# A change to a kernel

A Trainium2 kernel in raw Bass. Each change is traced through the code before it is run; then its result is given, and at the end why.

## The inputs

From the reference program:

~~~python
D_MODEL = 1024
BATCH = 1
SEQ = 256
DEPTH = 2
HEAD_DIM = 64
H_A = 8
KV_RANK = 128
H_IDX = 8
D_IDX = 64
TOPK_MAX = 256
H_B = 8
Q_BLOCK = 128
N_BUCKETS = 32
T5_MAX_DIST = 128
G_C = 8
CHUNK = 128
C_WIDTH = G_C * HEAD_DIM
G_D = 8
D_WIDTH = G_D * HEAD_DIM
CONV_W = 3
D_FF = 2816
N_EVEN = (DEPTH + 1) // 2
N_ODD = DEPTH // 2
ALPHA = (2.0 * DEPTH) ** 0.25
BETA = (8.0 * DEPTH) ** -0.25
LN_EPS = 1e-5
EVEN_WIDTHS = (H_A * HEAD_DIM, KV_RANK, H_IDX * D_IDX, D_IDX, H_IDX,
               H_B * HEAD_DIM, H_B * HEAD_DIM, H_B * HEAD_DIM, H_B)
ODD_WIDTHS = (C_WIDTH, C_WIDTH, D_WIDTH, D_WIDTH, D_WIDTH)
EVEN_PROJ = sum(EVEN_WIDTHS)
ODD_PROJ = sum(ODD_WIDTHS)
EVEN_MIX = H_A * HEAD_DIM + H_B * HEAD_DIM
ODD_MIX = C_WIDTH + D_WIDTH
F32 = jnp.float32
N_MIXERS = 4
GRID_W = 64
MEM_LEN = 256
NORM_EPS = 1e-6
ATT_HEADS = 16
ATT_KV_HEADS = 4
ATT_HEAD_DIM = D_MODEL // ATT_HEADS
ATT_Q_W = ATT_HEADS * ATT_HEAD_DIM
ATT_KV_W = ATT_KV_HEADS * ATT_HEAD_DIM
WINDOW = 128
def setup_inputs(seed=0):
    out = dict(first_inputs(seed))
    for name, value in second_inputs(seed + 1).items():
        if name != "x":
            out[name + "_2"] = value
    return out
def setup_inputs(seed=0):
    import zlib
    import numpy as np
    out = dict(_drawn_inputs(seed))
    spreads = {}
    factors = {'od_sgu_g': 25.086,
     'a_sink_2': 8.0,
     'b_lb_logits_2': 8.0,
     'ffn_conv_b_2': 3.322,
     'od_sgu_b': 2.695}
    for name, (base, spread) in spreads.items():
        noise = np.random.default_rng([zlib.crc32(name.encode()), seed]).standard_normal(out[name].shape)
        drawn = base * np.exp(spread * noise) if base else spread * noise
        out[name] = jnp.asarray(drawn.astype(out[name].dtype))
    for name, factor in factors.items():
        out[name] = (out[name] * factor).astype(out[name].dtype)
    return out
~~~

## The kernel

This version passes the check below. Parts that the changes do not touch are left out, as marked.

~~~python
from contextlib import ExitStack
import numpy as np
import concourse.bass as bass
from concourse import mybir
F32 = mybir.dt.float32
F32R = mybir.dt.float32r
BF16 = mybir.dt.bfloat16
I32 = mybir.dt.int32
ALU = mybir.AluOpType
ACT = mybir.ActivationFunctionType
AX = mybir.AxisListType
ALPHA = 4.0 ** 0.25
# ... lines 13 to 16 left out
NRAW = 3
NSPLIT = 3
ARENA = 14270
def schedule():
    s, first, fills = [], {}, []
    def add(name, n, w=2048, at=0, ends=None, key=None):
        first[key or name] = len(s)
        ends = ends or [1] * n
        s.extend((name, at + i, w, ends[i]) for i in range(n))
    def ffn(k, kind, layer):
        up, down = ("up1", "down1") if kind == 1 else ("up2", "down2")
        first["ffn", k] = len(s)
# ... lines 29 to 53 left out
    add("wa_q", 3, at=1, key="wa_p")
# ... lines 55 to 61 left out
    add("hg_v", 3, at=1, ends=[1, 1, 2], key="hg_w")
    add("hg_t", 16)
    add("hg_o", 2, at=4)
# ... lines 65 to 68 left out
    return s, first, fills
SCHED, FIRST, FILL = schedule()
# ... lines 71 to 96 left out
CC = {}
# ... lines 98 to 103 left out
PC = {}
# ... lines 105 to 112 left out
        self.sem, self.n = sem, 0
# ... lines 114 to 116 left out
class Arena:
    def __init__(self, ar):
        self.ar, self.at = ar, 0
    def __call__(self, n):
        a = self.at
        self.at += n
        assert self.at <= ARENA, self.at
# ... lines 124 to 130 left out
def program(nc, T, out):
    with ExitStack() as ctx:
        pe, ve, ac, po, sp = nc.tensor, nc.vector, nc.scalar, nc.gpsimd, nc.sync
# ... lines 134 to 139 left out
        raw = [sb(f"raw{i}", [128, 2048]) for i in range(NRAW)]
        whi = [sb(f"whi{i}", [128, 2048], F32R) for i in range(NSPLIT)]
        wlo = [sb(f"wlo{i}", [128, 2048], F32R) for i in range(NSPLIT)]
        XS = sb("XS", [128, 8, 512], F32R)
        MS = sb("MS", [128, 12, 512], F32R)
        xn = sb("xn", [128, 2, 1024])
# ... lines 146 to 155 left out
        bank = [ctx.enter_context(nc.psum_tensor(f"ps{i}", [128, 512], F32)) for i in range(8)]
# ... lines 157 to 177 left out
        d_out = sem("d_out")
        w_land = [sem(f"w_land{r}") for r in range(NRAW)]
        d_w0, w_hi0, w_lo0 = sem("d_w0"), sem("w_hi0"), sem("w_lo0")
        w_hi, w_lo_p, w_lo_v, w_done = sem("w_hi"), sem("w_lo_p"), sem("w_lo_v"), sem("w_done")
        dv, aa, pp = mark("dv"), mark("aa"), mark("pp")
# ... lines 183 to 185 left out
        x_tp, x_hi, x_lo = mark("x_tp"), mark("x_hi"), mark("x_lo")
        cb_in = mark("cb_in")
        half = mark("half")
        nv, nr, ly, tp = mark("nv"), mark("nr"), mark("ly"), mark("tp")
        xh, xs0, xs1, xr, sq = mark("xh"), mark("xs0"), mark("xs1"), mark("xr"), mark("sq")
        g_tp, g_cp = mark("g_tp"), mark("g_cp")
        ms_hi, ms_lo = mark("ms_hi"), mark("ms_lo")
        a_sc, a_mx, a_ex, a_nm, a_tn, a_va = (mark("a_" + k) for k in ("sc", "mx", "ex", "nm", "tn", "va"))
        a_pt = [mark("a_pt0"), mark("a_pt1")]
        def load(m):
            name, i, w, _ = SCHED[m]
            o = m - NRAW
            if o >= 0:
                if o not in PLACE:
                    sp.wait_ge(w_done, DONE[o])
                else:
                    if POOLT[o]:
                        sp.wait_ge(w_lo_p, LOP[o])
                    if not POOLT[o] or SHARED[o]:
                        sp.wait_ge(w_lo_v, LOV[o])
            if m == 0:
                sp.dma_start(raw[0][:, 0:1024], T[name][i][:, 0:1024]).then_inc(d_w0, 16)
                sp.dma_start(raw[0][:, 1024:2048], T[name][i][:, 1024:2048]).then_inc(w_land[0], 16)
                return
            sp.dma_start(raw[m % NRAW][:, 0:w], T[name][i]).then_inc(w_land[m % NRAW], 16)
        def landed(engine, m):
            engine.wait_ge(w_land[m % NRAW], 16 * (m // NRAW + 1))
        def parts_of(m):
            return whi[PLACE[m] % NSPLIT], wlo[PLACE[m] % NSPLIT]
        def high_part(m):
            if m in PLACE:
# ... lines 217 to 223 stand in the diff
                landed(ac, m)
                if p >= NSPLIT:
                    ac.wait_ge(w_done, DONE[SPLIT[p - NSPLIT]])
                ac.activation(parts_of(m)[0][:, 0:w], raw[m % NRAW][:, 0:w], ACT.Copy).then_inc(w_hi)
        def low_part_pool(m):
            if m in PLACE and POOLT[m]:
                r, (hi, lo), w = raw[m % NRAW], parts_of(m), SCHED[m][2]
                po.wait_ge(w_hi, PLACE[m] + 1)
                for a in range(0, w // 2 if SHARED[m] else w, 512):
                    c = slice(a, a + 512)
                    ins = po.tensor_tensor(lo[:, c], r[:, c], hi[:, c].bitcast(F32), ALU.subtract)
                ins.then_inc(w_lo_p)
        def low_part_dve(m):
            if m in PLACE and (not POOLT[m] or SHARED[m]):
# ... lines 238 to 244 stand in the diff
                    return
                ve.wait_ge(w_hi, PLACE[m] + 1)
                c = slice(w // 2 if SHARED[m] else 0, w)
                ve.tensor_tensor(lo[:, c], r[:, c], hi[:, c].bitcast(F32), ALU.subtract).then_inc(w_lo_v)
        ahead = {"act": 0, "pool": 0, "dve": 0, "sp": 0}
        def act_weights(m):
            while ahead["act"] <= min(m, NTILE - 1):
                high_part(ahead["act"])
                ahead["act"] += 1
        def pool_weights(m):
            while ahead["pool"] <= min(m, NTILE - 1):
                low_part_pool(ahead["pool"])
                ahead["pool"] += 1
        def dve_weights(m):
            while ahead["dve"] <= min(m, NTILE - 1):
                low_part_dve(ahead["dve"])
                ahead["dve"] += 1
        def sp_weights(m):
            while ahead["sp"] <= min(m, NTILE - 1):
                load(ahead["sp"])
                ahead["sp"] += 1
        def weights(m):
            if POOLT[m]:
                pe.wait_ge(w_lo_p, LOP[m])
            if not POOLT[m] or SHARED[m]:
                pe.wait_ge(w_lo_v, LOV[m])
# ... lines 271 to 285 stand in the diff
                    c = slice(1024 * i + 128 * k, 1024 * i + 128 * k + 128)
                    pe.matmul(d, hi[:, c], S[:, k, 0:256], start=(k == 0), stop=False)
                    pe.matmul(d, hi[:, c], S[:, k, 256:512], start=False, stop=False)
# ... lines 289 to 294 stand in the diff
            times = SCHED[tiles[-1]][3]
            got = [(i,) + parts_of(m) for i, m in enumerate(tiles)]
            seen = -1
            whole = list(range((n + 511) // 512))
            for tt in range(2):
                if times < 4:
                    parts = [(got, whole)]
                elif tt == 0:
                    parts = [(got[:-1], whole), (got[-1:], [0]), (got[-1:], [1])]
                else:
                    parts = [(got, [0]), (got, [1])]
                for some, hs in parts:
                    for i, hi, lo in some:
                        if i > seen:
                            weights(tiles[i])
                            seen = i
                        for j in range(per):
                            k = ks[i * per + j]
                            ready(k, tt)
                            sh = S[:, k, 128 * tt:128 * tt + 128]
                            sl = S[:, k, 256 + 128 * tt:384 + 128 * tt]
                            begin = first and i == 0 and j == 0
                            end = last and i == len(got) - 1 and j == per - 1
                            for p, (x, w) in enumerate(((sh, hi), (sh, lo), (sl, hi))):
                                for h in hs:
                                    ins = pe.matmul(accs[tt][h][:, 0:c], x, w[:, n * j + c * h:n * j + c * h + c],
                                                    start=(begin and p == 0), stop=(end and p == 2))
                    if times == 4 and len(hs) == 1:
                        ins.then_inc(w_done)
                if times == 2 or (times == 1 and tt == 1):
                    ins.then_inc(w_done)
        def output(m0, K, ready):
            n = K // 2
            for i in range(n - 2):
                accumulate([m0 + i], MS, [2 * i, 2 * i + 1], 1024, accs, ready, i == 0, False)
            accumulate([m0 + n - 2, m0 + n - 1], MS, list(range(K - 4, K)), 1024, accs, ready, False, True)
        def ms_ready(base, place=lambda k: k):
            return lambda k, tt: pe.wait_ge(ms_lo.sem, base + place(k) + 1)
        def xs_both(n):
            def ready(k):
                if k % 4 == 0:
                    pe.wait_ge(xs0.sem, 2 * n + k // 4 + 1)
                    pe.wait_ge(xs1.sem, 2 * n + k // 4 + 1)
            return ready
        def xs_half(n):
            return lambda k, tt: pe.wait_ge((xs1 if tt else xs0).sem, 2 * n + (2 if tt else k // 4 + 1))
        def no_wait(k, tt=0):
            return None
        def ms_high(chunk, src):
            ac.activation(MS[:, chunk, 0:256], src, ACT.Copy).then_inc(ms_hi.up())
        def ms_low(chunk, src):
            ve.wait_ge(ms_hi.sem, ms_lo.n + 1)
            ve.tensor_tensor(MS[:, chunk, 256:512], src, MS[:, chunk, 0:256].bitcast(F32),
                             ALU.subtract).then_inc(ms_lo.up())
# ... lines 349 to 356 stand in the diff
        def newton(dst, src, scale, eps, between=lambda: None):
            n = src.shape[1]
            a, b, y = nw[:, 0:n], nw[:, 16:16 + n], dst
            ve.tensor_scalar(a, src, scale, eps, ALU.mult, ALU.add).then_inc(dv.up())
            ve.wait_ge(dv.sem, dv.n)
            ve.tensor_scalar(y.bitcast(I32), a.bitcast(I32), -0.5, 1597463007.0, ALU.mult, ALU.add).then_inc(dv.up())
            ve.wait_ge(dv.sem, dv.n)
            ve.tensor_scalar(a, a, -0.5, None, ALU.mult).then_inc(dv.up())
            for _ in range(3):
                at = dv.n
                between()
                ve.wait_ge(dv.sem, at)
                ve.tensor_tensor(b, y, y, ALU.mult).then_inc(dv.up())
                at = dv.n
                between()
                ve.wait_ge(dv.sem, at)
                ve.tensor_tensor(b, b, a, ALU.mult).then_inc(dv.up())
                at = dv.n
                between()
                ve.wait_ge(dv.sem, at)
                ve.scalar_tensor_tensor(y, b, 1.5, y, ALU.add, ALU.mult).then_inc(dv.up())
            ve.wait_ge(dv.sem, dv.n)
        def acc_done(n, tt, h):
            return DONE[LAST[n]] - 3 + 2 * tt + h
        def xr_at(n, tt, h):
            return 4 * n + 2 * tt + h + 1
        def half_rows(h):
            return slice(512 * h, 512 * h + 512)
        def turn_bank(tt, q):
            return bank[4 + q if tt == 0 else 2 + q]
        def norm_pe(n):
            if n == 0:
                pe.transpose(bank[7][0:32, 0:128], pc[:, PC["rg"][0]:PC["rg"][1]], ident).then_inc(g_tp.up())
            rows = xn if n < 3 else yb
            for tt in range(2):
                for f, i, j in CUTS[n][tt]:
                    fill_pe(n, f, i, j)
                for q in range(2):
                    o = turn_bank(tt, q)
                    if n < 3:
                        pe.wait_ge(xr.sem, xr_at(n, tt, q))
# ... lines 398 to 407 left out
        def fill_pe(n, f, first, end):
            m = FILL[n][f]
            name, i = SCHED[m][0], SCHED[m][1]
            w = raw[m % NRAW]
            if first == 0:
                landed(pe, m)
                if n == 3 and name == "mem_k":
                    pe.wait_ge(xr.sem, xr_at(3, 0, 0))
            for x in range(first, end):
# ... lines 417 to 428 left out
        def fill_act(n):
            for f, m in enumerate(FILL[n]):
                name, i = SCHED[m][0], SCHED[m][1]
                if name == "mem_k":
                    ac.wait_ge(w_done, DONE[m])
                    ac.activation(MK[i // 2][:, 512 * (i % 2):512 * (i % 2) + 512], key_bank(n)[:, :], ACT.Copy).then_inc(f_out.up())
                elif i in (0, 3):
                    ac.wait_ge(w_done, DONE[m])
                    for tt in range(2):
                        ac.activation(MV[i // 2][:, 512 * tt:512 * tt + 512], bank[6 + tt][:, :], ACT.Copy).then_inc(f_out.up())
        def fill_dve(n):
            if n == 3:
                ve.wait_ge(w_done, DONE[FILL[n][0]])
                for tt in range(2):
                    c = slice(512 * tt, 512 * tt + 512)
# ... lines 444 to 449 left out
        def xs_views(tt, q):
            return (XS[:, 4 * q:4 * q + 4, 128 * tt:128 * tt + 128], XS[:, 4 * q:4 * q + 4, 256 + 128 * tt:384 + 128 * tt],
                    turn_bank(tt, q)[:, :].rearrange("p (k t) -> p k t", k=4))
        def xs_act(n, tt):
            for q in range(2):
                hi, lo, bv = xs_views(tt, q)
                ac.wait_ge(tp.sem, 4 * n + 2 * tt + q + 1)
                ac.activation(hi, bv, ACT.Copy).then_inc(xh.up())
        def xs_dve(n, tt):
            for q in range(2):
                hi, lo, bv = xs_views(tt, q)
                ve.wait_ge(xh.sem, 4 * n + 2 * tt + q + 1)
                ve.tensor_tensor(lo, bv, hi.bitcast(F32), ALU.subtract).then_inc((xs1 if tt else xs0).up())
        def layer_norm_dve(n, tt):
            o = 32 * tt
            for h in range(2):
                c = half_rows(h)
# ... lines 467 to 469 left out
                else:
                    ve.wait_ge(xr.sem, xr_at(n - 1, tt, h))
                ve.scalar_tensor_tensor(yb[:, tt, c], xn[:, tt, c], ALPHA, accs[tt][h][:, :], ALU.mult,
# ... lines 473 to 475 left out
            ve.wait_ge(dv.sem, dv.n)
            ve.bn_aggr(st[:, o + 12:o + 14], st[:, o:o + 12]).then_inc(dv.up())
            root_dve(st[:, o + 14:o + 15], st[:, o + 13:o + 14], 1.0, LN_EPS)
            ve.wait_ge(d_gb, 16 * (n + 1))
            for h in range(2):
                c = half_rows(h)
                ve.scalar_tensor_tensor(yb[:, tt, c], yb[:, tt, c], st[:, o + 12:o + 13], gb[:, 0, c], ALU.subtract,
                                        ALU.mult).then_inc(dv.up())
            root_ready()
            for h in range(2):
                c = half_rows(h)
                ve.wait_ge(dv.sem, dv.n - 1 + h)
                ve.scalar_tensor_tensor(xn[:, tt, c], yb[:, tt, c], st[:, o + 14:o + 15], gb[:, 1, c], ALU.mult,
                                        ALU.add).then_inc(xr.up())
        def squares_act(tt, src, at, waits):
            o = 32 * tt + at
            for h in range(2):
                c = 512 * (4 * tt + 2 * (at == 22) + h)
                ac.wait_ge(*waits[h])
                ac.activation(ar[:, c:c + 512], src(h), ACT.Square,
                              accum_out=st[:, o + h:o + h + 1]).then_inc(sq.up())
        got = {"sq": 0}
        def mean_square_dve(tt, at):
            o = 32 * tt + at
            got["sq"] += 2
# ... lines 501 to 507 stand in the diff
            ve.wait_ge(d_gb, 16 * (n + 1))
            ve.wait_ge(sq.sem, got["sq"] + 1)
# ... lines 510 to 526 stand in the diff
                ve.scalar_tensor_tensor(yb[:, tt, c], xn[:, tt, c], st[:, 32 * tt + 19:32 * tt + 20], gp[:, c], ALU.mult,
                                        ALU.mult).then_inc(ly.up())
        def norm_dve(n):
            if n < 3:
                layer_norm_dve(n, 0)
                layer_norm_dve(n, 1)
            elif n == 3:
                layer_norm_dve(n, 0)
                dve_weights(NEXT[n])
                layer_norm_dve(n, 1)
# ... lines 537 to 545 stand in the diff
                return
            xs_dve(n, 0)
            xs_dve(n, 1)
            fill_dve(n)
            dve_weights(NEXT[n] + 1)
        def norm_act(n):
            def of_acc(tt):
                squares_act(tt, lambda h: accs[tt][h][:, :], 22, [(w_done, acc_done(n, tt, h)) for h in range(2)])
            def of_x(tt):
                squares_act(tt, lambda h: xn[:, tt, half_rows(h)], 16, [(xr.sem, xr_at(n, tt, h)) for h in range(2)])
            if n == 0:
                ac.wait_ge(g_tp.sem, 1)
                ac.activation(gp[0:32, 0:128], bank[7][0:32, 0:128], ACT.Copy).then_inc(g_cp.up())
            if n == 3:
                of_x(0)
                of_x(1)
            elif n > 3:
                for tt in range(2):
                    of_acc(tt)
                    if n < 7:
                        of_x(tt)
            if n < 7:
                xs_act(n, 0)
                if n == 5:
                    act_weights(NEXT[n] + 1)
                xs_act(n, 1)
# ... lines 572 to 579 left out
                    root_pool(st[:, 51:52])
            else:
                for o in (0, 32):
                    root_pool(st[:, o + 25:o + 26])
                    if n < 7:
                        root_pool(st[:, o + 19:o + 20])
            if n < 7:
                pool_weights(NEXT[n] + 1)
        def gains_sp(n):
            if n == 0:
                sp.wait_ge(a_sc.sem, 8)
            elif n == 6:
                sp.wait_ge(h_fa.sem, 8)
            else:
                sp.wait_ge(xr.sem, xr_at(n - 1, 1, 1))
            src, rows = (T["c_ln"][n], 2) if n < 4 else (T["c_rg"][n - 4], 1)
            ap = bass.AP(tensor=src.tensor, offset=src.offset, ap=[[0, 128], [1, 1024 * rows]])
            sp.dma_start(gb[:, 0:rows, :].rearrange("p a d -> p (a d)"), ap).then_inc(d_gb, 16)
        def next_gain_sp(n):
            if n == 3:
                sp.wait_ge(g_cp.sem, 1)
                sp.dma_start(pre.rearrange("n (k p) -> (n k) p", p=128), gp[0:32, 0:128]).then_inc(d_pre, 16)
                sp.wait_ge(d_pre, 16)
            else:
                sp.wait_ge(ly.sem, 4 * (n - 3))
# ... lines 605 to 611 stand in the diff
                    pe.wait_ge(b_out.sem, h - 3)
                a = PC["relb"][0] + h
                pe.matmul(bank[h % 4][:, 0:384], pc[0:32, a:a + 1].to_broadcast([32, 128]), onehot[0:32, :],
                          start=True, stop=True).then_inc(b_row.up())
        def mem_pe():
            pe.wait_ge(b_out.sem, 8)
            for q in range(4):
                for tt in range(2):
                    pe.wait_ge(m_rw.sem, tt + 1)
                    for i in range(2):
                        k = 2 * q + i
                        last = pe.transpose(bank[q][:, 256 * i + 128 * tt:256 * i + 128 * tt + 128],
                                            gb[:, tt, 128 * k:128 * k + 128], ident)
                last.then_inc(m_tp.up())
        def prelude_pe():
            pe.wait_ge(d_id, 16)
            for tt in range(2):
                pe.wait_ge(d_x[tt], 16)
                for q in range(2):
                    o = bank[x_bank[tt][q]]
                    for i in range(4):
                        k = 4 * q + i
                        last = pe.transpose(o[:, 128 * i:128 * i + 128], xn[:, tt, 128 * k:128 * k + 128], ident)
                    last.then_inc(x_tp.up())
        def x_views(tt, q):
            return (XS[:, 4 * q:4 * q + 4, 128 * tt:128 * tt + 128], XS[:, 4 * q:4 * q + 4, 256 + 128 * tt:384 + 128 * tt],
                    bank[x_bank[tt][q]][:, :].rearrange("p (k t) -> p k t", k=4))
        def prelude_act():
            for tt in range(2):
                for q in range(2):
                    hi, lo, bv = x_views(tt, q)
                    ac.wait_ge(x_tp.sem, 2 * tt + q + 1)
                    ac.activation(hi, bv, ACT.Copy).then_inc(x_hi.up())
            act_weights(1)
        def mem_act():
            ac.wait_ge(d_pc, 16)
            for k in range(8):
                ac.wait_ge(m_tp.sem, k // 2 + 1)
                ac.activation(MEM[:, k, :], bank[k // 2][:, 256 * (k % 2):256 * (k % 2) + 256], ACT.Copy,
                              scale=col("memg", k)).then_inc(m_ev.up())
        def bias_rows_dve(heads):
            for h in heads:
                ve.wait_ge(b_row.sem, h + 1)
                ve.tensor_copy(rb[:, 384 * h:384 * h + 384], bank[h % 4][:, 0:384]).then_inc(b_out.up())
        def prelude_dve():
            ve.memset(mhalf, -0.5).then_inc(half.up())
            for tt in range(2):
                for q in range(2):
                    hi, lo, bv = x_views(tt, q)
                    ve.wait_ge(x_hi.sem, 2 * tt + q + 1)
                    ve.tensor_tensor(lo, bv, hi.bitcast(F32), ALU.subtract).then_inc(x_lo.up())
            dve_weights(1)
            bias_rows_dve(range(8))
            ve.wait_ge(m_sq.sem, 2)
            newton(st[:, 22:24], st[:, 20:22], 1.0 / 1024, RMS_EPS)
            for tt in range(2):
                ve.tensor_scalar(gb[:, tt, :], gb[:, tt, :], st[:, 22 + tt:23 + tt], None, ALU.mult).then_inc(m_rw.up())
            ve.wait_ge(d_cb, 16)
            ve.tensor_copy(cb[:, :], mask).then_inc(cb_in.up())
        def prelude_pool():
            po.wait_ge(half.sem, 1)
        def prelude_sp():
# ... lines 674 to 680 stand in the diff
            for i in range(2):
                sp.dma_start(gb[:, i, :], T["mem_2"][0, 128 * i:128 * i + 128]).then_inc(d_mem[i], 16)
            sp.dma_start(mask, T["c_mask"]).then_inc(d_cb, 16)
            sp.dma_start(cc[:, 128:], T["c_f32"][:, 128:]).then_inc(d_cc, 16)
            sp_weights(4)
            sp.wait_ge(b_out.sem, 8)
            sp.dma_start(skew.rearrange("h (p n) -> p h n", n=384), rb.rearrange("p (h n) -> p h n", h=8)).then_inc(d_skw, 16)
        def top_pe(h, base, s, score):
            if h >= 2:
                pe.wait_ge(a_ex.sem, base + h - 1)
            score(s[h % 2]).then_inc(a_sc.up())
        def turn_pe(h, base, t, P, pairs):
            pe.wait_ge(a_nm.sem, base + h + 1)
            if h >= 2:
                pe.wait_ge(a_pt[h % 2].sem, (base + h) // 2)
            p = P[h % len(P)]
            for a, b in pairs:
                last = pe.transpose(t[h % 2][:, b:b + 128], p[:, a:a + 128], ident)
            last.then_inc(a_tn.up())
        def turned_pe(h, base):
            pe.wait_ge(a_pt[h % 2].sem, (base + h) // 2 + 1)
        def top_dve(h, base, s, NM, segs, sink=None):
            nm = NM[h % 4]
            ve.wait_ge(a_sc.sem, base + h + 1)
            if sink is None and segs[0] == (0, 128):
# ... lines 706 to 710 left out
            if sink is not None:
# ... lines 712 to 715 left out
        def soft_act(h, base, s, P, NM, segs, sink=None):
# ... lines 717 to 722 left out
            if sink is not None:
                ins = ac.activation(nm[:, 6:8], nm[:, 0:2], ACT.Exp, bias=sink[0])
            ins.then_inc(a_ex.up())
        def normal_dve(h, base, P, NM, segs, sink=None):
            nm, p = NM[h % 4], P[h % len(P)]
            ve.wait_ge(a_ex.sem, base + h + 1)
            if sink is not None:
# ... lines 730 to 736 left out
        def copy_act(h, base, t, PT, n):
            if h % 2 == 0:
# ... lines 739 to 741 left out
                ac.activation(PT[0][:, 0:n], t[0][:, 0:n], ACT.Copy).then_inc(a_pt[0].up())
# ... lines 743 to 753 left out
        CT = R(256)
        QI, KI, QX, VB = R(1024), R(256), R(2048), R(1024)
        WK, WV = R(512), R(512)
        QA, CN = QI, KI
        S = R(384)
        RR = [R(384) for _ in range(2)]
        eP = [S] + [R(384) for _ in range(2)] + [RR[0]]
        WI, M8 = R(32), R(16)
        MB = R(192).bitcast(BF16)
        eNM = [R(8) for _ in range(4)]
        QL = [R(256) for _ in range(2)] + [RR[1][:, 0:256]]
        ePT = [R(384) for _ in range(2)]
        KX = gb2
        hx4 = lambda ap, r: ap.rearrange("p (c r t) -> p c r t", r=2, t=256)[:, :, r, :]
        e_ac, e_wi, e_ix, e_re, e_fw = mark("e_ac"), mark("e_wi"), mark("e_ix"), mark("e_re"), mark("e_fw")
        e_fz, e_ab, e_ln, e_cum, e_mb = mark("e_fz"), mark("e_ab"), mark("e_ln"), mark("e_cum"), mark("e_mb")
        e_cn, e_ct, e_qp, e_ql, e_oa, e_po = (mark("e_" + k) for k in ("cn", "ct", "qp", "ql", "oa", "po"))
        esegs = [(0, 128), (128, 384)]
        epairs = [(0, 0), (128, 128), (256, 256)]
        eS, eT, ePAIR = [bank[0], bank[1]], [bank[2], bank[3]], [bank[4], bank[5]]
        ea, ev_, eb, ec, eo = FIRST["ev_a"], FIRST["ev_v"], FIRST["ev_b"], FIRST["ev_c"], FIRST["ev_o"]
        E0 = MS0["even"]
        AT_QB, AT_KB, AT_QA, AT_VB, AT_CT = [6, 8, 10, 12], [7, 9, 11, 15], [16, 17, 17, 18], 14, 5
        def x_ready(k):
            if k == 0:
                pe.wait_ge(x_lo.sem, 3)
# ... lines 780 to 786 stand in the diff
            project(ea + 1, bank[5])
            bias_rows_pe(range(4, 8))
            project(ea + 2, bank[6])
            mem_pe()
            pe.wait_ge(e_ac.sem, 1)
            pe.wait_ge(x_lo.sem, 4)
            for tt in range(2):
                ins = pe.transpose(bank[7][:, 16 * tt:16 * tt + 16], FW[0:16, 128 * tt:128 * tt + 128], ident[0:16, 0:16])
            ins.then_inc(e_fw.up())
            for h in range(0, 8, 2):
                pe.wait_ge(e_ac.sem, 3 + h // 4)
                if h >= 4:
                    pe.wait_ge(e_re.sem, h - 2)
                else:
                    pe.wait_ge(m_ev.sem, 8)
                for tt in range(2):
                    a, b = esegs[tt]
                    c = 256 * (h // 2) + 128 * tt
                    for r in range(2):
                        q = slice(64 * r, 64 * r + 64)
                        ins = pe.matmul(bank[(h + r) % 4][:, a:b], QI[q, c:c + 128], KI[q, 0:b - a], start=True, stop=True)
                        if tt == 1:
                            ins.then_inc(e_ix.up())
            project(ea + 3, bank[4])
            project(ea + 4, bank[5])
            project(ea + 5, bank[6])
            pe.wait_ge(e_wi.sem, 1)
            project(ea + 6, bank[7])
            pe.wait_ge(e_re.sem, 8)
            acc = [[bank[0]], [bank[1]]]
            accumulate([ev_], XS, [0, 1, 2, 3], 512, acc, no_wait, True, False)
            accumulate([ev_ + 1], XS, [4, 5, 6, 7], 512, acc, no_wait, False, True)
            pe.wait_ge(e_ac.sem, 6)
            project(eb, bank[4])
            pe.wait_ge(e_cum.sem, 8)
            pe.wait_ge(cb_in.sem, 1)
            for i in range(-2, 22):
# ... lines 824 to 840 left out
                if i == 0:
                    pe.wait_ge(e_ac.sem, 12)
                    project(eb + 1, bank[7])
                if i == 3:
                    pe.wait_ge(e_ac.sem, 17)
                    project(ec, bank[7])
# ... lines 847 to 875 left out
        def latent_query(h):
            q = slice(64 * (h % 2), 64 * (h % 2) + 64)
# ... lines 878 to 914 left out
        def even_act():
            def out_of(m, i, dst, scale=1.0):
                ac.wait_ge(w_done, DONE[m])
                b = bank[4 + [0, 1, 2, 0, 1, 2, 3, 0, 0, 0, 3, 3][m - ea]]
                ac.activation(dst, b[:, 256 * i:256 * i + 256], ACT.Copy, scale=scale).then_inc(e_ac.up())
            def heads_of(m, i, dst, c, scale=1.0):
                ac.wait_ge(w_done, DONE[m])
                b = bank[4 + [0, 1, 2, 0, 1, 2, 3, 0, 0, 0, 3, 3][m - ea]]
                for r in range(2):
                    p = slice(64 * r, 64 * r + 64)
                    ins = ac.activation(dst[p, 512 * c + 256 * r:512 * c + 256 * r + 256], b[p, 256 * i:256 * i + 256], ACT.Copy,
                                        scale=scale)
                ins.then_inc(e_ac.up())
            act_weights(ea + 2)
            out_of(ea, 0, FW)
            out_of(ea, 1, KI)
# ... lines 931 to 933 left out
            for j in range(2):
                act_weights(ea + 3 + j)
                if j:
                    mem_act()
                ac.wait_ge(w_done, DONE[ea + 1 + j])
                ac.activation(QI[:, 512 * j:512 * j + 512], bank[5 + j][:, :], ACT.Copy, scale=0.125).then_inc(e_ac.up())
# ... lines 940 to 944 left out
            act_weights(ea + 5)
            z = slice(0, 104)
# ... lines 947 to 954 left out
            out_of(ea + 3, 0, CT)
            ac.wait_ge(d_skw, 16)
            heads_of(ea + 3, 1, QX, 0, 0.125)
            for j in range(3):
                act_weights(ea + 6 + j)
                heads_of(ea + 4 + j, 0, KX, j)
                heads_of(ea + 4 + j, 1, QX, j + 1, 0.125)
            act_weights(ev_ + 3)
            for tt in range(2):
                ac.wait_ge(w_done, DONE[ev_ + 1] - 1 + tt)
                ac.activation(VB[:, 512 * tt:512 * tt + 512], bank[tt][:, :], ACT.Copy).then_inc(e_ac.up())
# ... lines 966 to 968 left out
            for i in range(-2, 22):
# ... lines 970 to 981 left out
                if i == 1:
                    ac.wait_ge(w_done, DONE[eb + 1])
                    ac.activation(QA[:, 256:768], bank[7][:, :], ACT.Copy).then_inc(e_ac.up())
# ... lines 985 to 988 left out
                if 0 <= i - 6 < 8:
# ... lines 990 to 993 left out
                    ac.activation(QL[h % 3], bank[7][:, 0:256], ACT.Copy, scale=0.125).then_inc(e_ql.up())
# ... lines 995 to 998 left out
        def even_dve():
# ... lines 1000 to 1030 left out
            z = slice(0, 104)
# ... lines 1032 to 1087 left out
        def even_sp():
            sp_weights(ea + 6)
# ... lines 1090 to 1095 left out
            sp_weights(eo + 1)
# ... lines 1097 to 1105 left out
        def ffn_pe(k):
            n = 2 * k
            ready = ms_ready(MS0[k])
            for m in range(11):
                for j in (2 * m, 2 * m + 1):
# ... lines 1111 to 1114 left out
                    project(ffn_up(k, j), bank[4 + j % 4], xs_both(n) if j == 0 else None)
# ... lines 1116 to 1122 left out
        def ffn_act(k):
            act_weights(ffn_up(k, 1) + 1)
            for j in range(22):
# ... lines 1126 to 1131 left out
                if k < 2:
                    for a in range(2):
                        ins = ac.activation(g[:, 256 * a:256 * a + 256], o[:, 256 * a:256 * a + 256], ACT.Copy, scale=w[a][2])
# ... lines 1135 to 1180 left out
        def ffn_sp(k):
            sp_weights(ffn_up(k, 10) + 4)
# ... lines 1183 to 1185 left out
            sp_weights(NEXT[2 * k + 1])
# ... lines 1187 to 1203 left out
        def odd_pe():
            accumulate([ov], XS, [0, 1, 2, 3], 512, [[bank[0]], [bank[1]]], xs_half(1), True, False)
            accumulate([ov + 1], XS, [4, 5, 6, 7], 512, [[bank[0]], [bank[1]]], xs_half(1), False, True)
            project(ot, bank[4])
            project(ot + 1, bank[5])
            filled(1)
            project(ot + 2, bank[6])
            project(ot + 3, bank[7])
            pe.wait_ge(o_u.sem, 1)
            project(ot + 4, bank[4])
            pe.wait_ge(o_u.sem, 2)
            project(ot + 5, bank[5])
            pe.wait_ge(o_wl.sem, 2)
            pe.wait_ge(d_sb, 16)
            for c in range(4):
# ... lines 1219 to 1222 left out
                w = slice(256 * c, 256 * c + 256)
                for tt in range(2):
                    d = o[:, 256 * tt:256 * tt + 256]
                    x = slice(512 * tt + 128 * c, 512 * tt + 128 * c + 128)
# ... lines 1227 to 1230 left out
            for j in range(2):
                pe.wait_ge(o_x.sem, j + 1)
                project(ot + 6 + j, bank[6 + j])
            output(oo, 8, ms_ready(M0))
        def odd_act():
# ... lines 1236 to 1246 left out
            ac.activation(WH, SW, ACT.Copy).then_inc(o_wh.up())
            for i in range(4):
                act_weights(ot + i + 4)
                if i == 1:
                    ac.wait_ge(o_vn.sem, 1)
                    ac.activation(XH, XC, ACT.Copy).then_inc(o_xh.up())
# ... lines 1253 to 1255 left out
                ac.activation(GC[i % 2], bank[[6, 7, 4, 5][i]][:, 0:256], ACT.Copy).then_inc(o_gc.up())
# ... lines 1257 to 1267 left out
        def odd_dve():
# ... lines 1269 to 1313 left out
            for c in range(4):
                ve.wait_ge(o_mx.sem, c + 1)
                ve.wait_ge(o_u.sem, 2)
                for r in range(2):
                    p = slice(64 * r, 64 * r + 64)
# ... lines 1319 to 1334 left out
        def odd_sp():
# ... lines 1336 to 1338 left out
            sp_weights(ov + 2)
            sp.wait_ge(xr.sem, xr_at(1, 1, 1))
            sp.dma_start(SB, bass.AP(tensor=T["od_sgu_b"].tensor, offset=0, ap=[[0, 1], [1, 1024]])).then_inc(d_sb, 16)
            sp_weights(oo + 1)
# ... lines 1343 to 1360 left out
        def cross_value(X, h, at):
            if h >= 2:
                pe.wait_ge(ms_lo.sem, X.ms1 + h - 1)
            for s in range(2):
                last = pe.matmul(X.vbank[h % 2][:, 0:256], X.MV[:, 512 * s + 128 * h:512 * s + 128 * h + 128],
                                 X.PT[at % 2][:, 256 * s:256 * s + 256], start=(s == 0), stop=(s == 1))
            last.then_inc(a_va.up())
        def cross_query_act(X, j):
            ac.wait_ge(w_done, DONE[X.m0 + j])
            ac.activation(X.XQ[:, 512 * j:512 * j + 512], X.pbank[j][:, :], ACT.Copy,
# ... lines 1371 to 1394 left out
        def window_pe():
            project(wk, bank[4], xs_both(3))
            filled(3)
            project(wq, bank[6])
            rotate_pe(0, bank[7])
            accumulate([wv], XS, list(range(8)), 256, [[bank[0]], [bank[1]]], no_wait, True, True)
            pe.wait_ge(r_out.sem, 1)
            rotate_pe(1, bank[7])
            project(wp, bank[5])
            for i in range(-2, 26):
# ... lines 1405 to 1417 left out
                if i in (0, 1):
                    pe.wait_ge(r_in.sem, 2)
                    project(wp + 1, bank[6], blocks=(i,))
                if i in (5, 6):
                    pe.wait_ge(r_in.sem, 4)
                    project(wp + 2, bank[6], blocks=(i - 5,))
                if i in (8, 9):
                    pe.wait_ge(r_in.sem, 5)
                    project(wx, bank[6], blocks=(i - 8,))
                if i in (11, 12):
                    pe.wait_ge(r_out.sem, 5)
                    project(wx + 1, bank[7], blocks=(i - 11,))
# ... lines 1430 to 1434 left out
        def window_score(o, i):
            c, r, h = whead(i)
            pe.wait_ge(r_qs.sem, 2 + c // 2)
            for tt in range(2):
                t = slice(128 * tt, 128 * tt + 128)
# ... lines 1440 to 1464 left out
        def rope_in_act(i):
# ... lines 1466 to 1468 left out
            ac.activation(wQ[i % 2], bank[[4, 6, 5, 6, 6][i]][:, :], ACT.Copy, scale=0.125 if i else 1.0).then_inc(r_in.up())
# ... lines 1470 to 1479 left out
        def head_rows(r):
            return slice(64 * r, 64 * r + 64)
        def split_act(i):
            ac.wait_ge(r_out.sem, i + 1)
            for r in range(2):
                if i == 0:
                    src = KR[head_rows(r), :].rearrange("p (j t) -> p j t", j=2)
                    ac.activation(KD[head_rows(1 - r), :, r, :], src, ACT.Copy)
                    ins = ac.activation(KD[head_rows(r), :, r, :], src, ACT.Copy)
                else:
                    src = QR[head_rows(r), 512 * i - 512:512 * i].rearrange("p (c t) -> p c t", c=2)
                    ins = ac.activation(QS[head_rows(r), 2 * i - 2:2 * i, r, :], src, ACT.Copy)
# ... lines 1492 to 1507 left out
        def window_act():
# ... lines 1509 to 1515 left out
            for tt in range(2):
                ac.wait_ge(w_done, DONE[wv] - 1 + tt)
                ac.activation(VN[:, 256 * tt:256 * tt + 256], bank[tt][:, 0:256], ACT.Copy).then_inc(r_vn.up())
# ... lines 1519 to 1579 left out
        def window_sp():
            sp_weights(wo + 3)
# ... lines 1582 to 1601 left out
        assert R.at <= 10306
# ... lines 1603 to 1622 left out
        def hgrn_pe():
            accumulate([hv], XS, [0, 1], 1024, accs, xs_half(6 - 1), True, False)
            filled(5)
            project(hx, bank[4], xs_both(6 - 1))
            project(hx + 1, bank[5])
            accumulate([hw], XS, [2, 3], 1024, accs, no_wait, False, False)
            for i in range(2):
                top_pe(i, HB, xS, lambda o, i=i: cross_score(X1, o, i))
            accumulate([hw + 1], XS, [4, 5], 1024, accs, no_wait, False, False)
# ... lines 1632 to 1636 left out
            accumulate([hw + 2], XS, [6, 7], 1024, accs, no_wait, False, True)
# ... lines 1638 to 1640 left out
            for n in range(10):
                if n < 8:
# ... lines 1643 to 1646 left out
                    project(at_z(n), BZ[n % 2])
# ... lines 1648 to 1657 left out
                if n < 8:
# ... lines 1659 to 1662 left out
                    project(at_q(n), BQ[n % 2])
# ... lines 1664 to 1681 left out
        def scores_pe(h):
# ... lines 1683 to 1688 left out
            for tile in range(2):
                for i in range(4):
                    o = 128 * tile + 32 * i
                    r = slice(32 * i, 32 * i + 32)
                    pe.matmul(MAIN[r, 256 * tile + o:256 * tile + o + 32], kf[:, o:o + 32], qf[:, o:o + 32], start=True, stop=True)
                    pe.matmul(DIAG[r, 32 * tile:32 * tile + 32], kb[:, o:o + 32], qb[:, o:o + 32], start=True, stop=True)
            for i in range(4):
                near, far = slice(32 * i, 32 * i + 32), slice(64 * i + 32, 64 * i + 64)
# ... lines 1697 to 1700 left out
            for half_, X in ((64, X2_), (128, X3_)):
                for o in range(0, 256, 2 * half_):
                    L_, R_ = slice(o, o + half_), slice(o + half_, o + 2 * half_)
# ... lines 1704 to 1722 left out
        def hgrn_act():
# ... lines 1724 to 1738 left out
            for tt in range(2):
                for h in range(2):
                    ac.wait_ge(w_done, DONE[hw + 2] - 1 + tt)
                    ac.activation(HV[:, tt, 512 * h:512 * h + 512], accs[tt][h][:, :], ACT.Copy).then_inc(h_vn.up())
# ... lines 1743 to 1885 left out
        def differences_dve(h):
# ... lines 1887 to 1891 left out
            at = dv.n
            ve.tensor_tensor_scan(CS[:, 0:256], M32, lf[:, 0, 1:257], 0.0, ALU.mult, ALU.add)
            ve.tensor_tensor_scan(CS[:, 256:512], lf[:, 1, 0:256], M32, 0.0, ALU.add, ALU.mult).then_inc(dv.up())
            ve.wait_ge(dv.sem, at)
# ... lines 1896 to 1955 left out
        def hgrn_sp():
            sp_weights(LAST[6])
# ... lines 1958 to 2012 left out
        def gpsimd_program():
            prelude_pool()
            even_pool()
            norm_pool(0)
            ffn_pool(0)
            norm_pool(1)
            odd_pool()
            norm_pool(2)
            ffn_pool(1)
            norm_pool(3)
            window_pool()
            norm_pool(4)
            ffn_pool(2)
            norm_pool(5)
            hgrn_pool()
            norm_pool(6)
            ffn_pool(3)
            norm_pool(7)
        def sync_program():
            prelude_sp()
            even_sp()
            ffn_sp(0)
            odd_sp()
            ffn_sp(1)
            window_sp()
# ... lines 2038 to 2047 stand in the diff
        gpsimd_program()
        sync_program()
def constants():
    f = np.float32
    cc = np.zeros((128, NCC), f)
    p, j = np.arange(128)[:, None], np.arange(128)[None, :]
    def put(name, a):
        lo, hi = CC[name]
        cc[:, lo:hi] = a
    put("ident", p == j)
    put("cmf", np.where(j <= p, 0.0, -1e37))
    put("tril", p <= j)
    t = np.arange(256)
    put("m64", (t % 64 != 0)[None])
    put("ones", 1.0)
    m1 = np.ones((128, 2, 256))
    mb = np.zeros((128, 2, 32))
    for tile in range(2):
        for s in range(128):
            b = s // 32
            lo = 128 * tile + 32 * b
            m1[s, tile, lo:lo + 32] = (np.arange(lo, lo + 32) >= 128 * tile + s)
            mb[s, tile] = (np.arange(lo, lo + 32) <= 128 * tile + s)
    put("m1", m1.reshape(128, 512))
    put("mbc", mb.reshape(128, 64))
    inv = f(10000.0) ** (-np.arange(32, dtype=f) / f(32))
# ... lines 2074 to 2091 left out
def layouts(d):
# ... lines 2093 to 2101 left out
    def span(lo, n=1):
        return [np.arange(lo + 128 * i, lo + 128 * i + 128) for i in range(n)]
# ... lines 2104 to 2155 left out
    def put(name, v):
        lo, hi = PC[name]
        par[:v.shape[0], lo:hi] = v
# ... lines 2159 to 2187 left out
~~~

## The check

Each version is built for the chip and then run in the instruction-level simulator with its race detector on. The run must end, and the outputs must be finite and agree with the reference within bounds. A version can fail by a data race, a semaphore race, a deadlock, NaN or inf, wrong values, a read of memory that it has not written, or a refusal by the build. The simulator fills memory that was never written with NaN and refuses most reads of bytes that still belong to an earlier tile.

## Change 1, to the kernel above

~~~diff
--- before.py
+++ after.py
@@ -217,7 +217,8 @@
                 p, w = PLACE[m], SCHED[m][2]
                 if m == 0:
                     ac.wait_ge(d_w0, 16)
-                    ac.activation(whi[0][:, 0:1024], raw[0][:, 0:1024], ACT.Copy).then_inc(w_hi0)
+                    for c in (slice(0, 512), slice(512, 1024)):
+                        ac.activation(whi[0][:, c], raw[0][:, c], ACT.Copy).then_inc(w_hi0)
                     landed(ac, 0)
                     ac.activation(whi[0][:, 1024:2048], raw[0][:, 1024:2048], ACT.Copy).then_inc(w_hi)
                     return
@@ -238,7 +239,7 @@
                 r, (hi, lo), w = raw[m % NRAW], parts_of(m), SCHED[m][2]
                 if m == 0:
                     a, b = slice(0, 1024), slice(1024, 2048)
-                    ve.wait_ge(w_hi0, 1)
+                    ve.wait_ge(w_hi0, 2)
                     ve.tensor_tensor(lo[:, a], r[:, a], hi[:, a].bitcast(F32), ALU.subtract).then_inc(w_lo0)
                     ve.wait_ge(w_hi, 1)
                     ve.tensor_tensor(lo[:, b], r[:, b], hi[:, b].bitcast(F32), ALU.subtract).then_inc(w_lo_v)
@@ -271,15 +272,9 @@
             return parts_of(m)
         def project(m, o, ready=None, blocks=(0, 1)):
             S = XS
-            if m == 0:
-                pe.wait_ge(w_lo0, 1)
-                hi, lo = parts_of(0)
-            else:
-                hi, lo = weights(m)
+            hi, lo = weights(m)
             for i in blocks[:SCHED[m][2] // 1024]:
                 d = o[:, 256 * i:256 * i + 256]
-                if m == 0 and i == 1:
-                    weights(0)
                 for k in range(8):
                     if ready and i == 0:
                         ready(k)
@@ -289,6 +284,21 @@
                     last = pe.matmul(d, lo[:, c], S[:, k, 0:256], start=False, stop=(k == 7))
             if blocks[-1] == 1:
                 last.then_inc(w_done)
+        def project_first(o):
+            hi, lo = parts_of(0)
+            d = o[:, 0:256]
+            for k in range(8):
+                if k % 4 == 0:
+                    pe.wait_ge(x_hi.sem, 3 + k // 4)
+                    pe.wait_ge(w_hi0, 1 + k // 4)
+                pe.matmul(d, hi[:, 128 * k:128 * k + 128], XS[:, k, 0:256], start=(k == 0), stop=False)
+            for k in range(8):
+                x_ready(k)
+                pe.matmul(d, hi[:, 128 * k:128 * k + 128], XS[:, k, 256:512], start=False, stop=False)
+            pe.wait_ge(w_lo0, 1)
+            for k in range(8):
+                pe.matmul(d, lo[:, 128 * k:128 * k + 128], XS[:, k, 0:256], start=False, stop=(k == 7))
+            project(0, o, blocks=(1,))
         def accumulate(tiles, S, ks, n, accs, ready, first, last):
             per = 2048 // n
             c = min(n, 512)
@@ -349,8 +359,8 @@
         def root_dve(dst, src, scale, eps):
             ve.wait_ge(dv.sem, dv.n)
             ve.tensor_scalar(dst, src, scale, eps, ALU.mult, ALU.add).then_inc(nv.up())
-        def root_ready():
-            ve.wait_ge(nr.sem, nv.n)
+        def root_ready(n=None):
+            ve.wait_ge(nr.sem, nv.n if n is None else n)
         def root_pool(dst):
             po.wait_ge(nv.sem, nr.n + 1)
             po.tensor_tensor(dst, dst, mhalf, ALU.pow).then_inc(nr.up())
@@ -501,7 +511,7 @@
             ve.wait_ge(sq.sem, got["sq"])
             ve.tensor_tensor(st[:, o + 2:o + 3], st[:, o:o + 1], st[:, o + 1:o + 2], ALU.add).then_inc(dv.up())
             root_dve(st[:, o + 3:o + 4], st[:, o + 2:o + 3], 1.0 / 1024, RMS_EPS)
-        def residual_dve(n, tt):
+        def residual_dve(n, tt, between=lambda: None):
             def gained(h):
                 c = half_rows(h)
                 ve.tensor_tensor(yb[:, tt, c], accs[tt][h][:, :], gb[:, 0, c], ALU.mult).then_inc(dv.up())
@@ -510,17 +520,20 @@
             gained(0)
             mean_square_dve(tt, 22)
             gained(1)
-            root_ready()
-            ve.wait_ge(dv.sem, dv.n)
+            at, root = dv.n, nv.n
+            between()
+            root_ready(root)
+            ve.wait_ge(dv.sem, at)
             for h in range(2):
                 c = half_rows(h)
                 ve.wait_ge(xr.sem, xr_at(n - 1, tt, h))
                 ve.scalar_tensor_tensor(xn[:, tt, c], yb[:, tt, c], st[:, 32 * tt + 25:32 * tt + 26], xn[:, tt, c],
                                         ALU.mult, ALU.add).then_inc(xr.up())
-        def gained_dve(n, tt):
-            mean_square_dve(tt, 16)
+        def gained_dve(n, tt, root=None):
+            if root is None:
+                mean_square_dve(tt, 16)
             ve.wait_ge(d_gp, 16 * (n - 2))
-            root_ready()
+            root_ready(root)
             for h in range(2):
                 c = half_rows(h)
                 ve.wait_ge(xr.sem, xr_at(n, tt, h))
@@ -537,9 +550,11 @@
                 gained_dve(n, 0)
                 gained_dve(n, 1)
             elif n < 7:
-                for tt in range(2):
-                    residual_dve(n, tt)
-                    gained_dve(n, tt)
+                residual_dve(n, 0)
+                mean_square_dve(0, 16)
+                first = nv.n
+                residual_dve(n, 1, lambda: gained_dve(n, 0, first))
+                gained_dve(n, 1)
             else:
                 residual_dve(n, 0)
                 residual_dve(n, 1)
@@ -605,7 +620,7 @@
             src = pre[n - 3]
             sp.dma_start(gp[:, :], bass.AP(tensor=src.tensor, offset=src.offset, ap=[[0, 128], [1, 1024]])).then_inc(d_gp, 16)
         rb, onehot, mask = ar[:, 5376:8448], ar[:, 8448:8832], ar[:, 11152:11536]
-        x_bank = [[6, 7], [4, 5]]
+        x_bank = [[6, 7], [2, 3]]
         def bias_rows_pe(heads):
             for h in heads:
                 if h >= 4:
@@ -674,7 +689,7 @@
             sp.dma_start(cc[:, 0:128], T["c_f32"][:, 0:128]).then_inc(d_id, 16)
             for i in range(2):
                 sp.dma_start(xn[:, i, :], T["x"][0, 128 * i:128 * i + 128]).then_inc(d_x[i], 16)
-            sp_weights(0)
+            sp_weights(1)
             sp.dma_start(pc[:, :], T["c_par"]).then_inc(d_pc, 16)
             sp.dma_start(onehot[0:32, :], T["c_onehot"]).then_inc(d_oh, 16)
             sp_weights(2)
@@ -780,7 +795,7 @@
             if k == 4:
                 pe.wait_ge(x_lo.sem, 4)
         def even_pe():
-            project(ea, bank[4], x_ready)
+            project_first(bank[4])
             pe.wait_ge(d_oh, 16)
             pe.wait_ge(d_pc, 16)
             bias_rows_pe(range(4))
@@ -2038,10 +2053,12 @@
             ffn_sp(2)
             hgrn_sp()
             ffn_sp(3)
-            for tt in range(2):
-                sp.wait_ge(xr.sem, xr_at(7, tt, 1))
-                sp.dma_start(out[0, 128 * tt:128 * tt + 128], xn[:, tt, :]).then_inc(d_out, 16)
-            sp.wait_ge(d_out, 32)
+            sp.wait_ge(xr.sem, xr_at(7, 0, 1))
+            sp.dma_start(out[0, 0:128], xn[:, 0, :]).then_inc(d_out, 16)
+            for h in range(2):
+                sp.wait_ge(xr.sem, xr_at(7, 1, h))
+                sp.dma_start(out[0, 128:256, half_rows(h)], xn[:, 1, half_rows(h)]).then_inc(d_out, 16)
+            sp.wait_ge(d_out, 48)
         tensor_program()
         scalar_program()
         vector_program()
~~~

### Trace

1. Hunks in order.
 - `high_part(0)`: the first activation becomes two 512-column ones, each incrementing `w_hi0`.
 - `low_part_dve(0)`: the wait on `w_hi0` goes from 1 to 2.
 - `project`: the m == 0 branch goes (`w_lo0` wait and late `weights(0)`).
 - `project_first(o)`: new; reads `whi[0]`, `wlo[0]`, XS and writes `o` = bank 4.
 - `root_ready(n=None)`: explicit `nr` target.
 - `residual_dve(..., between)` and `gained_dve(..., root)`: `at` and `root` captured, callback inserted.
 - `norm_dve`, n = 4..6: tile 0's gained rows move inside tile 1's residual.
 - `x_bank[1]`: banks 4, 5 become 2, 3.
 - `prelude_sp`: `sp_weights(0)` becomes `sp_weights(1)`.
 - `even_pe`: calls `project_first(bank[4])`.
 - `sync_program`: three output DMAs, `d_out` to 48.

2. Split activation. ACT waits `d_w0` 16, which covers raw[0] columns 0:1024. Trip 1 writes whi[0] 0:512 (`w_hi0` = 1), trip 2 writes 512:1024 (`w_hi0` = 2). Both increments come from ScalarE, whose queue is strict FIFO by the Trainium skill's "PSUM — Partial Sum Buffer", and each is attached to its activation. DVE reads 0:1024 after `w_hi0` 2, so both halves have been written. The operands are 512 columns in SBUF with the same dtypes as before.

3. `project_first`, high by high. k = 0 waits `x_hi` 3 and `w_hi0` 1. `prelude_act` increments in the order (tt0,q0), (tt0,q1), (tt1,q0), (tt1,q1). XS chunks 0..3, columns 0:256, need increments 1 and 3, so 3 suffices. Weight columns for k = 0..3 are 0:512. k = 4 waits `x_hi` 4 and `w_hi0` 2; k = 7 reads columns 896:1024. Everything read is written.

4. `project_first`, second and third loops. `x_ready(0)` waits `x_lo` 3 and `x_ready(4)` waits `x_lo` 4; the DVE order is the same as that of `x_hi`, so chunks 0..3 need 3 and 4..7 need 4. The third loop reads lo columns 0:1024 after `w_lo0` 1, attached to the DVE subtract over that slice. Is the sum right? `start` is set only at hi k = 0; 24 matmuls follow one another into one region, with all three products present, and `stop` is on the last.

5. Second block. `project(0, o, blocks=(1,))`: `blocks[:2]` is still `(1,)`, so i = 1 and columns are 1024:2048. `weights(0)` waits for the low part. That DVE subtract itself waits `w_hi` 1, so hi 1024:2048 is covered as well. Does its `start` at k = 0 spoil block 0? It clears bits over the bank, but not data, and block 0 receives no further matmul. `blocks[-1] == 1`, so `w_done` gets its one increment, as before. The values in `LOV[0]` and `POOLT[0]` are left out; the removed code called the same `weights(0)` before this same block. The other removed wait, `w_lo0` 1, reappears in `project_first`.

6. Why the banks move. Bank 4 is now written from `x_hi` 3 on, while DVE may still subtract from the second tile's banks. With `x_bank[1]` = 2, 3, DVE reads 2 and 3 while PE writes 4: different banks, so no collision. Bank 4 is next read by ACT after `w_done` of `ea`.

7. Are banks 2 and 3 reused too early? `bias_rows_pe(range(4))` writes bank 2 at h = 2 and bank 3 at h = 3. PE has already passed `x_lo` 4 in `x_ready(4)`. The fourth DVE subtract is the last reader of bank 3 and the third of bank 2; each follows the ACT read through `x_hi`. `mem_pe` waits `b_out` 8. Bank 5 goes to `project(ea + 1)`, and now has no earlier reader.

8. Could the prelude stall? PE issues all transposes first; ACT does four `x_hi` copies and then `act_weights(1)`; DVE does four `x_lo` and then `dve_weights(1)`. No ACT or DVE step up to there waits for `project_first`. `load(1)` has m < NRAW, therefore no release wait, and writes raw[1] under `w_land[1]`. The later `sp_weights(2)` then loads only tile 2.

9. Norm n = 4..6, root counts. DVE now issues roots in the order `residual_dve(n,0)` to st 25, `mean_square_dve(0,16)` to st 19, residual 1 to st 57, then `gained_dve(n,1)` to st 51. Pool runs `for o in (0, 32)` with o+25, then o+19: 25, 19, 57, 51. Same order. If `nv` stands at N before, `first` = N+2; the callback waits `nr` N+2, so st 19 is the finished power. `root` = N+3 covers st 57. Pool does not need the fourth root to deliver the third.

10. Square counts. ACT order is acc0, x0, acc1, x1: two increments each. DVE needs base+1 and +2, then +4, then +5 and +6, then +8. `of_x(0)` waits for the two `xr` increments of tile 0, which DVE issues before its +4 wait. `of_acc(1)` needs only `w_done` from finished matmuls. No cycle. The `got["sq"] + 1` wait still keeps DVE off accs[1][0] until ACT's square of it is done; the second half follows the +6 wait.

11. Data in the callback. `gained_dve(n, 0, first)` reads xn[:,0] and writes yb[:,0], each half after `xr_at(n,0,h)`, whose instruction was also the last reader of that yb half. Tile 1's gained products lie in yb[:,1], which is untouched. Does the callback disturb `at`? With `root` given it skips the mean square and increments only `ly`, so `dv` at `at` still names `gained(1)`. Tile 1 squares use st 54..57, separate from 16..19.

12. Consumers. `ly` still counts tile 0's halves before tile 1's; `xr` order is unchanged. `next_gain_sp` waits for all four `ly` of a norm before replacing gp. Its gp wait at tile 0 formerly came before tile 1's `xr`, so the new order asks nothing earlier of SP. Tile 0's transposes go to banks 4, 5; tile 1's go to 2, 3 only after its own gains, if the left-out `ly` wait is as the counts suggest; that wait is not altered. For n = 3 `root` is None, so `mean_square_dve` and `nv.n` stay as before. For n = 7 `between` does nothing.

13. Output. `xr_at(7,0,1)` = 30, `xr_at(7,1,0)` = 31, `xr_at(7,1,1)` = 32. The first half of xn[:,1] is stored after 31, while DVE writes only the other half. Three DMAs of 16 make 48 and the only `d_out` wait asks for all 48, so no partial count is used. The column ranges 0:512 and 512:1024 cover the rows.

14. Weighing. No race, cycle, unwritten read or changed sum was found. The riskiest new access is PE writing bank 4 before the low parts exist; `x_bank = [[6, 7], [2, 3]]` closes it, with `x_ready(4)` guarding the later bias rows in banks 2 and 3. The roots close on Pool's 25, 19 order. Residual risk lies in the left-out waits. The forecast is that the version passes.

Verdict before the run: it passes the check (chance of passing: 92 in 100).

### Result

The version passed the check. It also gave the right result on a Trainium2 chip.

## Why change 1 passed

A near version failed with a data race:

~~~text
PsumBankConflict: PSUM bank conflict (core 0): PE WRITE(ps4) and the earlier DVE READ(ps4) both use PSUM bank 4, partitions 0-31, and nothing orders them: the earlier instruction is DVE instruction #4 and engine PE is only synchronized with DVE instructions through #0.
Prior Instruction I-12198 : DVE TensorTensor wait:S[s_x_hi]>=3 out=[dt.float32r@XS_set+384:[[4096, 128], [512, 4], [1, 128]]] in=[dt.float32@ps4_set:[[512, 128], [1, 512]], dt.float32@XS_set+128:[[4096, 128], [512, 4], [1, 128]]] op=AluOpType.subtract  update:S[s_x_lo]++1
[cut]
~~~

From that version to this one:

~~~diff
--- before.py
+++ after.py
@@ -621,5 +621,5 @@
             sp.dma_start(gp[:, :], bass.AP(tensor=src.tensor, offset=src.offset, ap=[[0, 128], [1, 1024]])).then_inc(d_gp, 16)
         rb, onehot, mask = ar[:, 5376:8448], ar[:, 8448:8832], ar[:, 11152:11536]
-        x_bank = [[6, 7], [4, 5]]
+        x_bank = [[6, 7], [2, 3]]
         def bias_rows_pe(heads):
             for h in heads:
~~~

The weak point is the early start of `project_first(bank[4])`. Its first matmuls wait only on `x_hi` 3 and `w_hi0` 1, both raised by ScalarE, so no DVE subtract need have finished. DVE reads each transposed bank once more for the low part. `x_bank = [[6, 7], [2, 3]]` keeps those reads off bank 4. Banks 2 and 3 are next written by `bias_rows_pe(range(4))`, after `x_ready(4)` has waited `x_lo` 4 in PE's own program.

The near version had `[[6, 7], [4, 5]]`. Its message names DVE's read of `ps4` after `x_hi` 3 with output at `XS_set+384`. That is the low part of tile 1, q = 0. PE, synchronized with DVE only "through #0", writes the same bank. The earlier kernel also used banks 4 and 5, but `project(ea, bank[4], x_ready)` waited `x_lo` 3 before its first matmul, which put that read first.

The rule, from the Trainium skill's "PSUM — Partial Sum Buffer" and the message: two engines on one bank and the same quadrant need an order between them. The page says that on the chip this raises `PSUM_COLLISION`; the near version on a chip is not run.

In the later norms, the explicit `root_ready(root)` targets agree with Pool's order 25, 19, 57, 51.

The trace in hindsight. The forecast was right. Step 6 decided it: PE may write bank 4 before the low parts exist, and the move to banks 2 and 3 separates the accesses; step 7 closes their reuse. Recounted: 24 matmuls into block 0, roots at st 25, 19, 57 and 51, `xr` 30, 31 and 32, `d_out` 48. Step 5 leaves `LOV[0]` and `POOLT[0]` to left-out lines, and step 12 leans on a left-out `ly` wait before the transposes; the pass settles both for the simulator's check, and the chip run gave the right result too.

To carry over. When a consumer's first wait is moved from a later signal (`x_lo`) to an earlier one (`x_hi`), list every read that the later signal also ordered, including reads of the PSUM bank that the consumer writes, and check that each has another order or another bank.
